# A change to a kernel

A Trainium2 kernel in Tile. Each change is traced through the code before it is run; then its result is given, and at the end why.

## The inputs

From the reference program:

~~~python
D_MODEL = 1024
BATCH = 1
SEQ = 256
DEPTH = 1
N_HEADS = 8
HEAD_DIM = D_MODEL // N_HEADS
ATTN_WIDTH = N_HEADS * HEAD_DIM
CONV_WIDTH = D_MODEL
CONV_KERNEL = 31
MOBA_BLOCK = 256
MOBA_TOPK = 3
Q_CHUNK = 64
D_FF = -(-8 * D_MODEL // (3 * 256)) * 256
EPS = 1e-6
IN_SPLITS = (CONV_WIDTH, CONV_WIDTH, ATTN_WIDTH, ATTN_WIDTH, ATTN_WIDTH, D_MODEL, D_MODEL)
IN_WIDTH = sum(IN_SPLITS)
kernel_name = 'hybrid_conformer_conv_moba_swiglu'
_first_inputs = setup_inputs
_narrow_inputs = setup_inputs
_drawn_inputs = setup_inputs
def setup_inputs(seed: int = 0) -> dict:
    key = jax.random.key(seed)
    ks = jax.random.split(key, 20)
    f32 = jnp.float32
    def nrm(k, shape, fan_in):
        return jax.random.normal(k, shape, f32) * (fan_in ** -0.5)
    def gain(k, shape):
        return 1.0 + 0.01 * jax.random.normal(k, shape, f32)
    def bias(k, shape):
        return 0.01 * jax.random.normal(k, shape, f32)
    return {
        'x': jax.random.normal(ks[0], (BATCH, SEQ, D_MODEL), f32),
        'norm1_g': gain(ks[1], (DEPTH, D_MODEL)),
        'w_in': nrm(ks[2], (DEPTH, D_MODEL, IN_WIDTH), D_MODEL),
        'dw_w': nrm(ks[3], (DEPTH, CONV_KERNEL, CONV_WIDTH), CONV_KERNEL),
        'dw_b': bias(ks[4], (DEPTH, CONV_WIDTH)),
        'conv_ln_g': gain(ks[5], (DEPTH, CONV_WIDTH)),
        'conv_ln_b': bias(ks[6], (DEPTH, CONV_WIDTH)),
        'w_conv_out': nrm(ks[7], (DEPTH, CONV_WIDTH, D_MODEL), CONV_WIDTH),
        'q_norm_g': gain(ks[8], (DEPTH, HEAD_DIM)),
        'k_norm_g': gain(ks[9], (DEPTH, HEAD_DIM)),
        'w_attn_out': nrm(ks[10], (DEPTH, ATTN_WIDTH, D_MODEL), ATTN_WIDTH),
        'w_out': nrm(ks[11], (DEPTH, D_MODEL, D_MODEL), D_MODEL),
        'norm2_g': gain(ks[12], (DEPTH, D_MODEL)),
        'w_ffn_gate': nrm(ks[13], (DEPTH, D_MODEL, D_FF), D_MODEL),
        'w_ffn_up': nrm(ks[14], (DEPTH, D_MODEL, D_FF), D_MODEL),
        'w_ffn_down': nrm(ks[15], (DEPTH, D_FF, D_MODEL), D_FF),
    }
def setup_inputs(seed=0):
    import zlib
    import numpy as np
    out = dict(_first_inputs(seed))
    spreads = {}
    factors = {'norm1_g': 8.0,
     'dw_b': 7.615,
     'conv_ln_g': 8.0,
     'conv_ln_b': 8.0,
     'q_norm_g': 8.0,
     'k_norm_g': 8.0,
     'norm2_g': 8.0}
    for name, (base, spread) in spreads.items():
        noise = np.random.default_rng([zlib.crc32(name.encode()), seed]).standard_normal(out[name].shape)
        drawn = base * np.exp(spread * noise) if base else spread * noise
        out[name] = __import__('jax').numpy.asarray(drawn.astype(out[name].dtype))
    for name, factor in factors.items():
        out[name] = (out[name] * factor).astype(out[name].dtype)
    return out
def setup_inputs(seed=0):
    out = dict(_narrow_inputs(seed))
    wider = {'dw_b': 4.81, 'conv_ln_g': 7.59, 'conv_ln_b': 7.52, 'norm2_g': 4.64}
    for name, times in wider.items():
        mean = out[name].mean()
        out[name] = (mean + times * (out[name] - mean)).astype(out[name].dtype)
    return out
def setup_inputs(seed=0):
    import zlib
    import numpy as np
    out = dict(_drawn_inputs(seed))
    spreads = {}
    factors = {}
    for name, (base, spread) in spreads.items():
        noise = np.random.default_rng([zlib.crc32(name.encode()), seed]).standard_normal(out[name].shape)
        drawn = base * np.exp(spread * noise) if base else spread * noise
        out[name] = __import__('jax').numpy.asarray(drawn.astype(out[name].dtype))
    for name, factor in factors.items():
        out[name] = (out[name] * factor).astype(out[name].dtype)
    return out
~~~

## The kernel

This version passes the check below. Lines that stand in the diff are not repeated here, as marked.

~~~python
from collections import defaultdict
from contextlib import ExitStack
import concourse.bass as bass
import concourse.tile as tile
from concourse import mybir
from concourse.masks import make_identity
from concourse._compat import with_exitstack
F32 = mybir.dt.float32
F32R = mybir.dt.float32r
BF16 = mybir.dt.bfloat16
AF = mybir.ActivationFunctionType
ALU = mybir.AluOpType
PSUM = bass.MemoryType.PSUM
P = 128
D = 1024
S = 256
T = S // P
H = 8
KC = 31
FF = 2816
KD = D // P
# ... lines 22 to 27 stand in the diff
C_DB, C_LG, C_LB, C_G2 = (KD * i for i in range(4))
# ... lines 29 to 85 stand in the diff
            at["dma"] += 1
    def on_pool(i):
        return POOL_FROM <= i < POOL_TO and i % POOL_EVERY == POOL_EVERY - 1
# ... lines 89 to 96 stand in the diff
                if i == 0:
                    split_x(part.start)
                nc.scalar.copy(hi[i][:, part, :], r[:, part, :])
                eng.tensor_sub(lo[i][:, part, :], r[:, part, :], hi[i][:, part, :].bitcast(F32))
            at["split"] += 1
    def pair(name):
        return (
# ... lines 104 to 133 stand in the diff
    nc.gpsimd.memset(mone, -1.0)
    dist = cst.tile([P, 3, P], F32, name="dist")
    for b, base in ((0, 0), (1, -P), (2, 0)):
        nc.gpsimd.iota(dist[:, b, :], pattern=[[1, P]], base=base, channel_multiplier=-1,
                       allow_small_or_imprecise_dtypes=True)
    for b in (0, 2):
        nc.gpsimd.affine_select(out=dist[:, b, :], in_=dist[:, b, :], compare_op=ALU.is_ge, fill=-BIG,
                                base=0, pattern=[[-1, P]], channel_multiplier=1)
# ... lines 142 to 183 stand in the diff
            load["turn"] += 1
            ch = live[load["turn"] % len(live)]
            conv_tap(ch)
# ... lines 187 to 231 stand in the diff
        for t in range(T):
            for j in range(2):
                nc.tensor.transpose(tr[:, t, j * P : (j + 1) * P], cacc[2 * p + j][:, t * P : (t + 1) * P], ident)
# ... lines 235 to 241 stand in the diff
            nc.vector.bn_aggr(mv[:, t, :], bst[:, t])
        rsqrt_mean(lr, mv[:, :, 1], 1, T)
        for t in range(T):
            nc.vector.tensor_scalar(yt[0][:, t, :], yt[0][:, t, :], mv[:, t, 0:1], lr[:, t : t + 1],
                                    op0=ALU.subtract, op1=ALU.mult)
    def norm_back(k2):
        if not yT:
            yT[0] = pair("y")
        yh, yl = yT[0]
        tr = bank(f"yb{k2}", 2, S)
        sl = sm.tile([P, 2, S], F32, tag="u", name=f"sl{k2}")
        for j in range(2):
            for t in range(T):
                nc.tensor.transpose(tr[:, j, t * P : (t + 1) * P],
                                    yt[0][:, t, (k2 + j) * P : (k2 + j + 1) * P], ident)
        for j in range(2):
            k = k2 + j
            nc.scalar.activation(sl[:, j, :], tr[:, j, :], AF.Silu, bias=prm[:, C_LB + k : C_LB + k + 1],
                                 scale=prm[:, C_LG + k : C_LG + k + 1])
        nc.scalar.copy(yh[:, k2 : k2 + 2, :], sl)
        nc.vector.tensor_sub(yl[:, k2 : k2 + 2, :], sl, yh[:, k2 : k2 + 2, :].bitcast(F32))
    vs = {}
    qk = {}
    def normed(name, b):
        def done(slot, acc):
            st = {}
            def squares(t):
                if t == 0:
# ... lines 270 to 283 stand in the diff
                o = qk[name, b]
                for h in range(4):
                    nc.scalar.activation(o[:, t, h * P : (h + 1) * P], acc[t][:, h * P : (h + 1) * P], AF.Copy,
                                         scale=st["m"][:, t, h : h + 1])
            late[slot + 1].append(lambda: squares(0))
            late[slot + 2].append(lambda: squares(1))
            late[slot + 2].append(root)
            late[slot + 3].append(lambda: scale(0))
            pre[slot + 4].append(lambda: scale(1))
        return done
    def v_done(b):
        def done(slot, acc):
# ... lines 296 to 306 stand in the diff
        vh = slice(h * P, (h + 1) * P)
        halves = ((0, slice(0, 1)), (1, slice(1, 3)))
        s = {}
        def turn():
            tq = bank(f"tq{h}", 4, P)
# ... lines 312 to 323 stand in the diff
            nc.tensor.matmul(s["sc"][:, 1:3, :], s["q"][:, P:], s["k"], start=True, stop=True)
            most()
        def most():
            s["nmx"] = sm.tile([P, T], F32, tag="nmx", name=f"nmx{h}")
            for t, b in halves:
                nc.vector.tensor_tensor_reduce(s["bias"][:, b, :], s["sc"][:, b, :], s["bias"][:, b, :], scale=-1.0,
# ... lines 330 to 336 stand in the diff
                                     accum_out=den[:, t : t + 1])
            nc.gpsimd.tensor_tensor(den, den, mone, op=ALU.pow)
        def divide():
            for t, b in halves:
                nc.scalar.activation(s["p"][:, b, :], s["p"][:, b, :], AF.Copy, scale=s["den"][:, t : t + 1])
        def turn_p():
# ... lines 343 to 349 stand in the diff
                aoT[0] = pair("ao")
            pv = bank(f"pv{h}", S)
            nc.tensor.matmul(pv, vs[0][:, 0, vh], s["pT"][:, 0:2, :], start=True, stop=False)
            nc.tensor.matmul(pv[:, P:], vs[0][:, 1, vh], s["pT"][:, 2, :], start=False, stop=True)
            nc.scalar.copy(aoT[0][0][:, h, :], pv)
            nc.vector.tensor_sub(aoT[0][1][:, h, :], pv, aoT[0][0][:, h, :].bitcast(F32))
        for i in (first, slot, slot + 4, slot + 5):
            busy[i] += 1
        pe_side[first] += 0.45
        pe_side[slot] += 0.65
        pe_side[slot + 4] += 0.35
        pe_side[slot + 5] += 0.65
        dve_side[slot] += 0.7
        dve_side[slot + 5] += 0.35
        jobs[first].append(turn)
        jobs[slot].append(score)
        pre[slot + 2].append(expo)
# ... lines 367 to 505 stand in the diff
    def between(i, part):
        if i == 0:
            load_x(part.start, part.stop)
            if part.stop == G:
                load_x(2, 4)
# ... lines 511 to 619 stand in the diff
    feed, args = {}, []
    for name, a in arrays.items():
# ... lines 622 to 629 stand in the diff
~~~

## The check

Each version is built for the chip and then run in the instruction-level simulator with its race detector on. The run must end, and the outputs must be finite and agree with the reference within bounds. A version can fail by a data race, a semaphore race, a deadlock, NaN or inf, wrong values, a read of memory that it has not written, or a refusal by the build. The simulator fills memory that was never written with NaN and refuses most reads of bytes that still belong to an earlier tile. Tile gives a tile its slot at its first write; tiles of one tag take their slots in the order in which the code first writes them, while other ready work may be reordered; a deadlock over slots is found when the kernel is built.

## Change 1, to the kernel above

~~~diff
--- before.py
+++ after.py
@@ -22,6 +22,7 @@
 KF = FF // P
 CW = 512
 G = 2
+U = 8
 EPS = 1e-6
 BIG = 1e30
 N_DW = KD * KC
@@ -29,57 +30,62 @@
 C_QG = 4 * KD
 C_KG = C_QG + 1
 C_DW = C_KG + 1
-N_PAR = C_DW + N_DW
+N_PAR = 384
 RAW_BUFS = 5
-POOL_FROM, POOL_TO = 12, 60
+POOL_FROM, POOL_TO = 10, 58
 POOL_EVERY = 2
-SPL_BUFS = 8
-AHEAD = 6
+SPL_BUFS = 7
+AHEAD = 5
+RAW_CONV = 3
+RAW_FF = 3
+N_FROM = 6
 HEAD_STEP = ((0, 3, 6, 9), (0, 3, 5, 7))
-SLOT = 2.6
-LOW_PART = 1.14
-TAP = 0.4
-TAP_ALONE = 0.53
+SLOT = 2.75
+LOW_PART = 1.28
+TAP = 0.39
+TAP_ALONE = 0.45
 LAG = 1.0
-REFILL = 2
 WARM = 8
 TABLE_SLOT = 57
-class Chunk:
-    def __init__(self, name, w, lhs, nk, done):
-        self.name, self.w, self.lhs, self.nk, self.done = name, w, lhs, nk, done
+class Rows:
+    def __init__(self, name, w, act, nk, done):
+        self.name, self.w, self.act, self.nk, self.done = name, w, act, nk, done
+        self.acc = None
+class Cols:
+    def __init__(self, name, w, act, nk, done):
+        self.name, self.w, self.act, self.nk, self.done = name, w, act, nk, done
         self.acc = None
 @with_exitstack
-def hybrid_block(ctx: ExitStack, tc: tile.TileContext, x, xT, par, w_in, w_co, w_ao, w_o, w_gu, w_dn, out):
+def hybrid_block(ctx: ExitStack, tc: tile.TileContext, xT, par, w_cv, w_qkv, w_g, w_co, w_ao, w_o, w_gu, w_dn, out):
     nc = tc.nc
-    cst = ctx.enter_context(tc.tile_pool(name="cst", bufs=1))
     wp = ctx.enter_context(tc.tile_pool(name="wp", bufs=1))
     t8 = ctx.enter_context(tc.tile_pool(name="t8", bufs=2))
+    cst = ctx.enter_context(tc.tile_pool(name="cst", bufs=1))
     sm = ctx.enter_context(tc.tile_pool(name="sm", bufs=2))
     ps = ctx.enter_context(tc.tile_pool(name="ps", bufs=1, space=PSUM))
     early = ctx.enter_context(ExitStack())
     ea = early.enter_context(tc.tile_pool(name="ea", bufs=1))
     ctx.enter_context(tc.manual_schedule())
     def bank(name, *shape):
-        return ps.tile([P, *shape], F32, tag="tr", bufs=2, name=name)
+        return ps.tile([P, *shape], F32, tag="tr", bufs=4, name=name)
     slots = []
     pre, jobs, post, late = (defaultdict(list) for _ in range(4))
     busy = defaultdict(int)
     pe_side, dve_side = defaultdict(float), defaultdict(float)
-    def add(*chunks):
-        n = chunks[0].nk // G
-        parts = [range(n)] if len(chunks) == 1 else [range(n // 2), range(n // 2, n)]
-        for part in parts:
-            for c in chunks:
-                slots.extend((c, g) for g in part)
+    def add(c):
+        n = c.nk // G if isinstance(c, Rows) else c.w.shape[0]
+        slots.extend((c, g) for g in range(n))
     raw, hi, lo = {}, {}, {}
     at = {"dma": 0, "split": 0}
+    def shape_of(i):
+        return (G, CW) if isinstance(slots[i][0], Rows) else (U, P)
     def parts(i):
-        return [slice(j, j + 1) for j in range(G)] if i < 3 else [slice(0, G)]
+        return [slice(j, j + 1) for j in range(G)] if i < 3 else [slice(None)]
     def stream_dma(upto):
         while at["dma"] < min(upto, len(slots)):
             i = at["dma"]
             c, g = slots[i]
-            raw[i] = wp.tile([P, G, CW], F32, tag="raw", bufs=RAW_BUFS, name=f"raw{i}")
+            raw[i] = wp.tile([P, *shape_of(i)], F32, tag="raw", bufs=RAW_BUFS, name=f"raw{i}")
             for part in parts(i):
                 nc.sync.dma_start(raw[i][:, part, :], c.w[g][:, part, :])
                 between(i, part)
@@ -89,8 +95,8 @@
     def stream_split(upto):
         while at["split"] < min(upto, len(slots)):
             i = at["split"]
-            hi[i] = wp.tile([P, G, CW], F32R, tag="whi", bufs=SPL_BUFS, name=f"whi{i}")
-            lo[i] = wp.tile([P, G, CW], F32R, tag="wlo", bufs=SPL_BUFS, name=f"wlo{i}")
+            hi[i] = wp.tile([P, *shape_of(i)], F32R, tag="whi", bufs=SPL_BUFS, name=f"whi{i}")
+            lo[i] = wp.tile([P, *shape_of(i)], F32R, tag="wlo", bufs=SPL_BUFS, name=f"wlo{i}")
             r = raw.pop(i)
             eng = nc.gpsimd if on_pool(i) else nc.vector
             for part in parts(i):
@@ -104,30 +110,41 @@
             t8.tile([P, KD, S], F32R, tag="t8h", name=name + "h"),
             t8.tile([P, KD, S], F32R, tag="t8l", name=name + "l"),
         )
-    def mm3(c, i, g, t, acc=None, cols=slice(0, CW), first=0, last=None):
-        xh, xl = c.lhs()
-        acc = c.acc[t] if acc is None else acc
-        last = c.nk - 1 if last is None else last
+    def mm_rows(c, i, g, t):
+        xh, xl = c.act()
         tok = slice(t * P, (t + 1) * P)
         for j in range(G):
             k = g * G + j
-            nc.tensor.matmul(acc, xh[:, k, tok], hi[i][:, j, cols], start=(k == first), stop=False)
-            nc.tensor.matmul(acc, xl[:, k, tok], hi[i][:, j, cols], start=False, stop=False)
-            nc.tensor.matmul(acc, xh[:, k, tok], lo[i][:, j, cols], start=False, stop=(k == last))
+            nc.tensor.matmul(c.acc[t], xh[:, k, tok], hi[i][:, j, :], start=(k == 0), stop=False)
+            nc.tensor.matmul(c.acc[t], xl[:, k, tok], hi[i][:, j, :], start=False, stop=False)
+            nc.tensor.matmul(c.acc[t], xh[:, k, tok], lo[i][:, j, :], start=False, stop=(k == c.nk - 1))
+    def mm_cols(c, i, g, units, slot):
+        xh, xl = c.act()
+        for u in units:
+            n, k = divmod(g * U + u, c.nk)
+            if k == 0:
+                c.acc = ps.tile([P, S], F32, tag="mm", bufs=4, name=f"{c.name}{n}")
+            nc.tensor.matmul(c.acc, hi[i][:, u, :], xh[:, k, :], start=(k == 0), stop=False)
+            nc.tensor.matmul(c.acc, hi[i][:, u, :], xl[:, k, :], start=False, stop=False)
+            nc.tensor.matmul(c.acc, lo[i][:, u, :], xh[:, k, :], start=False, stop=(k == c.nk - 1))
+            if k == c.nk - 1:
+                c.done(slot, n, c.acc)
     prm = cst.tile([P, N_PAR], F32, name="prm")
-    xt = ea.tile([P, KD, S + 1], F32, tag="vs", name="xt")
-    xs = cst.tile([P, T, D], F32, name="xs")
+    xt = cst.tile([P, KD, S], F32, name="xt")
+    g1 = cst.tile([P, KD], F32, name="g1")
     warm = cst.tile([P, CW], BF16, name="warm")
     nc.vector.memset(warm, 0.0)
     tiny = cst.tile([P, 1], F32, name="tiny")
     def load_table(func):
         nc.scalar.activation(tiny, warm[:, :1], func)
-    load_table(AF.Sigmoid)
+    load_table(AF.Tanh)
     wps = bank("wps", CW)
     for _ in range(WARM):
         nc.tensor.matmul(wps, warm[:, :P], warm, start=True, stop=True)
     ident = cst.tile([P, P], F32, name="ident")
     make_identity(nc, ident)
+    allone = cst.tile([P, P], F32, name="allone")
+    nc.gpsimd.memset(allone, 1.0)
     mhalf = cst.tile([P, 8], F32, name="mhalf")
     nc.gpsimd.memset(mhalf, -0.5)
     mone = cst.tile([P, T], F32, name="mone")
@@ -142,42 +159,86 @@
     def rsqrt_mean(o, ss, n, width):
         nc.gpsimd.tensor_scalar(o, ss, 1.0 / n, EPS, op0=ALU.mult, op1=ALU.add)
         nc.gpsimd.tensor_tensor(o, o, mhalf[:, :width], op=ALU.pow)
-    xg, aoT, yT, mT, hT = {}, {}, {}, {}, {}
+    xg, xn, aoT, yT, mT, hT, hn = {}, {}, {}, {}, {}, {}, {}
     rstd = cst.tile([P, T], F32, name="rstd")
-    rhalf = cst.tile([P, T], F32, name="rhalf")
-    rstd2 = cst.tile([P, T], F32, name="rstd2")
     gqs = cst.tile([P, 1], F32, name="gqs")
+    row = {}
     def r1(t):
         return rstd[:, t : t + 1]
-    cacc, ca = {}, {}
+    def row_norm(which, sq):
+        def sums():
+            ss = bank(f"ss{which}", T)
+            for t in range(T):
+                nc.tensor.matmul(ss[:, t : t + 1], sq[:, t * P : (t + 1) * P], allone[:, :1], start=True, stop=True)
+            nc.vector.tensor_scalar(rstd, ss, 1.0 / D, EPS, op0=ALU.mult, op1=ALU.add)
+            nc.gpsimd.tensor_tensor(rstd, rstd, mhalf[:, :T], op=ALU.pow)
+            row["d"] = sm.tile([P, S], F32, tag="diag", bufs=1, name=f"diag{which}")
+            for t in range(T):
+                nc.gpsimd.tensor_scalar_mul(row["d"][:, t * P : (t + 1) * P], ident, r1(t))
+        def spread():
+            rb = bank(f"rb{which}", S)
+            for t in range(T):
+                nc.tensor.matmul(rb[:, t * P : (t + 1) * P], allone, row["d"][:, t * P : (t + 1) * P],
+                                 start=True, stop=True)
+            row[which] = cst.tile([P, S], F32, tag="row", bufs=1, name=f"row{which}")
+            nc.scalar.copy(row[which], rb)
+        return sums, spread
+    def normalize(src, g, to, k2, which):
+        n = sm.tile([P, 2, S], F32, tag="u", name=f"n{which}{k2}")
+        ks = slice(k2, k2 + 2)
+        for j in range(2):
+            nc.vector.scalar_tensor_tensor(n[:, j, :], src[:, k2 + j, :], g(k2 + j), row[which],
+                                           op0=ALU.mult, op1=ALU.mult)
+        nc.scalar.copy(to[0][:, ks, :], n)
+        nc.vector.tensor_sub(to[1][:, ks, :], n, to[0][:, ks, :].bitcast(F32))
+    def g1_of(k):
+        return g1[:, k : k + 1]
+    def g2_of(k):
+        return prm[:, C_G2 + k : C_G2 + k + 1]
+    cin, cacc, th = {}, {}, {}
     yt = {}
     bst = sm.tile([P, T, 4, 6], F32, bufs=1, name="bst")
     mv = sm.tile([P, T, 2], F32, bufs=1, name="mv")
     lr = sm.tile([P, T], F32, bufs=1, name="lr")
-    chains = [{"j": None, "k": 0, "next": b} for b in range(2)]
+    chains = [{"j": None, "k": 0} for _ in range(2)]
+    ready, ended = [], set()
     load = {"pe": 0.0, "dve": 0.0, "turn": 0}
-    def clear(ch):
-        j = ch["next"]
-        cv = ch["cv"] = ps.tile([P, KC - 1 + S], F32, tag=f"cv{j % 2}", bufs=1, name=f"cv{j}")
-        nc.vector.memset(cv[:, : KC - 1], 0.0)
-    def refill(ch):
-        j, cv = ch["next"], ch["cv"]
-        for t in range(T):
-            nc.tensor.transpose(cv[:, KC - 1 + t * P : KC - 1 + (t + 1) * P],
-                                ca[j // 2][:, t, (j % 2) * P : (j % 2 + 1) * P], ident)
-        cacc[j] = ea.tile([P, S], F32, tag="cacc", bufs=4, name=f"cacc{j}")
-        ch["j"], ch["k"], ch["next"] = j, 0, j + 2
+    def conv_done(slot, n, acc):
+        j, up = divmod(n, 2)
+        scaled = j < RAW_CONV
+        def gate():
+            th[j] = sm.tile([P, S], F32, tag="e0", bufs=3, name=f"th{j}")
+            src = acc
+            if scaled:
+                src = sm.tile([P, S], F32, tag="e2", name=f"cg{j}")
+                nc.vector.tensor_mul(src, acc, row["x"])
+            nc.scalar.activation(th[j], src, AF.Tanh, scale=0.5)
+        def value():
+            src = acc
+            if scaled:
+                src = sm.tile([P, S], F32, tag="e2", name=f"cu{j}")
+                nc.vector.tensor_mul(src, acc, row["x"])
+            cin[j] = ea.tile([P, KC - 1 + S], F32, tag="cin", bufs=8, name=f"cin{j}")
+            nc.gpsimd.memset(cin[j][:, : KC - 1], 0.0)
+            nc.vector.scalar_tensor_tensor(cin[j][:, KC - 1 :], th[j], 1.0, src, op0=ALU.add, op1=ALU.mult)
+            ready.append(j)
+        (pre if not scaled else late)[slot + 1].append(value if up else gate)
+        dve_side[slot + 1] += (0.48 if up else 0.0) + (0.48 if scaled else 0.0)
     def conv_tap(ch):
         j, k = ch["j"], ch["k"]
         w = prm[:, C_DW + j * KC + k : C_DW + j * KC + k + 1]
-        src = ch["cv"][:, k : k + S]
+        src = cin[j][:, k : k + S]
         if k == 0:
+            cacc[j] = ea.tile([P, S], F32, tag="cacc", bufs=4, name=f"cacc{j}")
             nc.vector.tensor_scalar(cacc[j], src, w, prm[:, C_DB + j : C_DB + j + 1], op0=ALU.mult, op1=ALU.add)
         else:
             nc.vector.scalar_tensor_tensor(cacc[j], src, w, cacc[j], op0=ALU.mult, op1=ALU.add)
         ch["k"] += 1
     def run_taps(slot, until):
         while load["dve"] + TAP <= until:
+            for ch in chains:
+                if ch["j"] is None and ready:
+                    ch["j"], ch["k"] = ready.pop(0), 0
             live = [ch for ch in chains if ch["j"] is not None]
             if not live:
                 return
@@ -187,45 +248,20 @@
             load["dve"] += TAP if len(live) > 1 else TAP_ALONE
             if ch["k"] == KC:
                 j, ch["j"] = ch["j"], None
-                want_refill(slot, ch)
-                if j % 2:
-                    last = j == KD - 1
-                    at_ = slot + 3
+                ended.add(j)
+                if j ^ 1 in ended:
+                    last = len(ended) == KD
+                    at_ = slot + 2
                     while not last and busy[at_] > 1:
                         at_ += 1
                     busy[at_] += 1
-                    jobs[at_].append(lambda p=j // 2: norm_stats(p))
+                    jobs[at_].append(lambda p=j // 2, last=last: norm_stats(p, last))
                     pe_side[at_] += 0.45
                     dve_side[at_] += 0.7
                     if last:
                         for i in range(4):
                             (post if i % 2 else jobs)[at_ + 2 + i // 2].append(lambda i=i: norm_back(2 * i))
-    def want_refill(slot, ch):
-        j = ch["next"]
-        if j < KD and j // 2 in ca:
-            clear(ch)
-            slot += REFILL
-            post[slot].append(lambda: refill(ch))
-            pe_side[slot] += 0.25
-            dve_side[slot] += 0.1
-    def conv_done(p):
-        def done(slot, acc):
-            first = slot + (2 if p == 0 else 1)
-            def gate():
-                a = ea.tile([P, T, 256], F32, tag="ca", bufs=4, name=f"ca{p}")
-                for t in range(T):
-                    sg = sm.tile([P, 256], F32, tag="e0", name=f"csg{p}{t}")
-                    nc.scalar.activation(sg, acc[t][:, :256], AF.Sigmoid, scale=r1(t))
-                    nc.vector.scalar_tensor_tensor(a[:, t, :], acc[t][:, 256:], r1(t), sg, op0=ALU.mult, op1=ALU.mult)
-                ca[p] = a
-                for ch in chains:
-                    if ch["j"] is None and ch["next"] // 2 == p:
-                        clear(ch)
-                        (jobs[first + 2] if p == 0 else post[first]).append(lambda ch=ch: refill(ch))
-            pre[first].append(gate)
-            dve_side[first] += 0.8
-        return done
-    def norm_stats(p):
+    def norm_stats(p, last):
         if not yt:
             yt[0] = ea.tile([P, T, D], F32, tag="yt", name="yt")
         tr = bank(f"ytr{p}", T, 256)
@@ -235,7 +271,7 @@
         nc.scalar.copy(yt[0][:, :, p * 256 : (p + 1) * 256], tr)
         for t in range(T):
             nc.vector.bn_stats(bst[:, t, p, :], tr[:, t, :])
-        if p == KD // 2 - 1:
+        if last:
             norm_scale()
     def norm_scale():
         for t in range(T):
@@ -270,14 +306,12 @@
                     st["sq"] = sm.tile([P, T, 4], F32, tag="sq", name="sq")
                 sq = st["sq"]
                 for h in range(4):
-                    junk = sm.tile([P, P], F32, tag="junk", name="junk")
-                    nc.scalar.activation(junk, acc[t][:, h * P : (h + 1) * P], AF.Square, scale=r1(t),
+                    junk = ea.tile([P, P], F32, tag="junk", bufs=2, name="junk")
+                    nc.scalar.activation(junk, acc[t][:, h * P : (h + 1) * P], AF.Square,
                                          accum_out=sq[:, t, h : h + 1])
             def root():
                 m = st["m"] = sm.tile([P, T, 4], F32, tag="m", name="m")
                 rsqrt_mean(m.rearrange("p t h -> p (t h)"), st["sq"].rearrange("p t h -> p (t h)"), P, 8)
-                for t in range(T):
-                    nc.gpsimd.tensor_scalar_mul(m[:, t, :], m[:, t, :], r1(t))
             def scale(t):
                 if t == 0:
                     qk[name, b] = ea.tile([P, T, CW], F32, tag=name, name=f"{name}{b}")
@@ -296,11 +330,17 @@
             def evac(t):
                 if not vs:
                     vs[0] = ea.tile([P, T, D], F32, tag="vs", name="vs")
-                nc.scalar.activation(vs[0][:, t, b * CW : (b + 1) * CW], acc[t], AF.Copy, scale=r1(t))
-            late[slot + 1].append(lambda: evac(0))
-            late[slot + 2].append(lambda: evac(1))
+                nc.scalar.activation(vs[0][:, t, b * CW : (b + 1) * CW], acc[t], AF.Copy,
+                                     scale=1.0 if b else r1(t))
+            late[slot + 1 if b else N_FROM - 1].append(lambda: evac(0))
+            late[slot + 2 if b else N_FROM].append(lambda: evac(1))
+        return done
+    def k_done(b):
+        def done(slot, acc):
+            normed("k", b)(slot, acc)
             for i in range(4):
-                head(slot + 1 + i, slot + 2 + HEAD_STEP[b][i], 4 * b + i)
+                first = slot + 5 + i
+                head(first, first + 1 + (HEAD_STEP[b][i] - i), 4 * b + i)
         return done
     def head(first, slot, h):
         hs = slice((h % 4) * P, (h % 4 + 1) * P)
@@ -312,12 +352,12 @@
             for i, n in enumerate("qk"):
                 for t in range(T):
                     nc.tensor.transpose(tq[:, 2 * i + t, :], qk[n, h // 4][:, t, hs], ident)
-            s["q"] = sm.tile([P, S], F32, tag="qT", bufs=4, name=f"qT{h}")
-            s["k"] = sm.tile([P, S], F32, tag="kT", bufs=4, name=f"kT{h}")
+            s["q"] = ea.tile([P, S], F32, tag="qT", bufs=4, name=f"qT{h}")
+            s["k"] = ea.tile([P, S], F32, tag="kT", bufs=4, name=f"kT{h}")
             nc.scalar.activation(s["q"], tq[:, 0:2, :], AF.Copy, scale=gqs)
             nc.scalar.activation(s["k"], tq[:, 2:4, :], AF.Copy, scale=prm[:, C_KG : C_KG + 1])
         def score():
-            s["bias"] = sm.tile([P, 3, P], F32, tag="bias", name=f"bias{h}")
+            s["bias"] = ea.tile([P, 3, P], F32, tag="bias", bufs=2, name=f"bias{h}")
             nc.scalar.mul(s["bias"], dist, 2.0 ** (-8.0 * (h + 1) / H))
             s["sc"] = bank(f"sc{h}", 4, P)
             nc.tensor.matmul(s["sc"][:, 0, :], s["q"][:, :P], s["k"][:, :P], start=True, stop=True)
@@ -330,7 +370,7 @@
                                                scalar=3.0e38, op0=ALU.add, op1=ALU.min,
                                                accum_out=s["nmx"][:, t : t + 1])
         def expo():
-            p = s["p"] = sm.tile([P, 3, P], F32, tag="p", name=f"p{h}")
+            p = s["p"] = ea.tile([P, 3, P], F32, tag="p", bufs=2, name=f"p{h}")
             den = s["den"] = sm.tile([P, T], F32, tag="den", name=f"den{h}")
             for t, b in halves:
                 nc.scalar.activation(p[:, b, :], s["bias"][:, b, :], AF.Exp, bias=s["nmx"][:, t : t + 1], scale=-1.0,
@@ -343,7 +383,7 @@
             tp = bank(f"tp{h}", 4, P)
             for i in range(3):
                 nc.tensor.transpose(tp[:, i, :], s["p"][:, i, :], ident)
-            s["pT"] = sm.tile([P, 3, P], F32, tag="pT", name=f"pT{h}")
+            s["pT"] = ea.tile([P, 3, P], F32, tag="pT", bufs=2, name=f"pT{h}")
             nc.scalar.copy(s["pT"], tp[:, 0:3, :])
         def values():
             if not aoT:
@@ -367,139 +407,115 @@
         pre[slot + 3].append(divide)
         jobs[slot + 4].append(turn_p)
         jobs[slot + 5].append(values)
-    sgs = ea.tile([P, 2, T, D], F32, tag="sgs", name="sgs")
+    sgs = ea.tile([P, 2, KD, S], F32, tag="sgs", name="sgs")
     mg = sgs[:, 1]
-    def gate_done(i, b):
-        def done(slot, acc):
-            def evac():
-                for t in range(T):
-                    nc.scalar.activation(sgs[:, i, t, b * CW : (b + 1) * CW], acc[t], AF.Tanh,
-                                         scale=rhalf[:, t : t + 1])
-            pre[slot + 1].append(evac)
-        return done
-    def attn_done(b):
-        cols = slice(b * CW, (b + 1) * CW)
-        def done(slot, acc):
-            def evac():
-                for t in range(T):
-                    nc.vector.scalar_tensor_tensor(mg[:, t, cols], mg[:, t, cols], 1.0, acc[t],
-                                                   op0=ALU.add, op1=ALU.mult)
+    def gate_done(slot, n, acc):
+        i, j = divmod(n, KD)
+        pre[slot + 1].append(lambda: nc.scalar.activation(sgs[:, i, j, :], acc, AF.Tanh, scale=0.5))
+    def attn_done(slot, j, acc):
+        late[slot + 1].append(lambda: nc.vector.scalar_tensor_tensor(mg[:, j, :], mg[:, j, :], 1.0, acc,
+                                                                    op0=ALU.add, op1=ALU.mult))
+        dve_side[slot + 1] += 0.48
+    def merge_done(slot, j, acc):
+        def evac():
+            if not mT:
+                mT[0] = pair("m")
+            mh, ml = mT[0]
+            u = sm.tile([P, S], F32, tag="e1", name=f"u{j}")
+            nc.vector.scalar_tensor_tensor(u, sgs[:, 0, j, :], 1.0, acc, op0=ALU.add, op1=ALU.mult)
+            nc.vector.tensor_add(u, mg[:, j, :], u)
+            nc.scalar.activation(mh[:, j, :], u, AF.Copy, scale=0.5)
+            nc.vector.scalar_tensor_tensor(ml[:, j, :], u, 0.5, mh[:, j, :].bitcast(F32),
+                                           op0=ALU.mult, op1=ALU.subtract)
+        pre[slot + 1].append(evac)
+    s2 = cst.tile([P, S], F32, name="s2")
+    def out_done(slot, j, acc):
+        def evac():
+            if not hT:
+                hT[0] = pair("h")
+            hh, hl = hT[0]
+            nc.vector.tensor_add(xt[:, j, :], xt[:, j, :], acc)
+            nc.scalar.activation(hh[:, j, :], xt[:, j, :], AF.Copy, scale=g2_of(j))
+            nc.vector.scalar_tensor_tensor(hl[:, j, :], xt[:, j, :], g2_of(j), hh[:, j, :].bitcast(F32),
+                                           op0=ALU.mult, op1=ALU.subtract)
+        def squares():
+            sq = s2 if j == 0 else sm.tile([P, S], F32, tag="e2", name=f"hsq{j}")
+            nc.scalar.activation(sq, xt[:, j, :], AF.Square)
+            if j:
+                nc.vector.tensor_add(s2, s2, sq)
+        pre[slot + 1].append(evac)
+        pre[slot + 1].append(squares)
+        if j == KD - 1:
+            sums, spread = row_norm("h", s2)
+            post[slot + 1].append(sums)
+            post[slot + 2].append(spread)
+            hn[0] = None
+            for i in range(KD // 2):
+                late[slot + 3 + i].append(lambda i=i: norm_h(i))
+    def norm_h(i):
+        if hn[0] is None:
+            hn[0] = pair("hn")
+        normalize(xt, g2_of, hn[0], 2 * i, "h")
+    ff, fs = {}, {}
+    def ffn_done(slot, n, acc):
+        j, up = divmod(n, 2)
+        scaled = j < RAW_FF
+        def gate():
+            src = acc
+            if scaled:
+                src = sm.tile([P, S], F32, tag="e2", name=f"fg{j}")
+                nc.vector.tensor_mul(src, acc, row["h"])
+            fs[j] = sm.tile([P, S], F32, tag="e0", bufs=3, name=f"fs{j}")
+            nc.scalar.activation(fs[j], src, AF.Silu)
+        def value():
+            if not ff:
+                early.close()
+                late_pool = ctx.enter_context(tc.tile_pool(name="ff", bufs=1))
+                ff[0] = (late_pool.tile([P, KF, S], F32R, name="fh"), late_pool.tile([P, KF, S], F32R, name="fl"))
+            fh, fl = ff[0]
+            src = acc
+            if scaled:
+                src = sm.tile([P, S], F32, tag="e2", name=f"fu{j}")
+                nc.vector.tensor_mul(src, acc, row["h"])
+            f = sm.tile([P, S], F32, tag="e1", name=f"f{j}")
+            nc.vector.tensor_mul(f, src, fs[j])
+            nc.scalar.copy(fh[:, j, :], f)
+            nc.vector.tensor_sub(fl[:, j, :], f, fh[:, j, :].bitcast(F32))
+        step = 3 if scaled and j == 0 else 1
+        late[slot + step].append(value if up else gate)
+    def down_done(slot, j, acc):
+        def evac():
+            o = sm.tile([P, S], F32, tag="o", name=f"o{j}")
+            nc.vector.tensor_add(o, acc, xt[:, j, :])
+            nc.sync.dma_start(out[j * P : (j + 1) * P, :], o)
+        if slot == len(slots) - 1:
+            ends.append(evac)
+        else:
             late[slot + 1].append(evac)
-        return done
-    def merge_done(b):
-        cols = slice(b * CW, (b + 1) * CW)
-        def done(slot, acc):
-            def evac():
-                for t in range(T):
-                    u = sm.tile([P, CW], F32, tag="u", name=f"u{b}{t}")
-                    nc.vector.scalar_tensor_tensor(u, sgs[:, 0, t, cols], 1.0, acc[t], op0=ALU.add, op1=ALU.mult)
-                    nc.vector.tensor_add(mg[:, t, cols], mg[:, t, cols], u)
-            def turn():
-                if not mT:
-                    mT[0] = pair("m")
-                mh, ml = mT[0]
-                for k2 in (4 * b, 4 * b + 2):
-                    tr = bank(f"mtr{k2}", 2, S)
-                    for j in range(2):
-                        for t in range(T):
-                            nc.tensor.transpose(tr[:, j, t * P : (t + 1) * P],
-                                                mg[:, t, (k2 + j) * P : (k2 + j + 1) * P], ident)
-                    nc.scalar.activation(mh[:, k2 : k2 + 2, :], tr, AF.Copy, scale=0.5)
-                    nc.vector.scalar_tensor_tensor(ml[:, k2 : k2 + 2, :], tr, 0.5, mh[:, k2 : k2 + 2, :].bitcast(F32),
-                                                   op0=ALU.mult, op1=ALU.subtract)
-            pre[slot + 1].append(evac)
-            jobs[slot + 2].append(turn)
-        return done
-    s2 = sm.tile([P, T, 2], F32, bufs=1, name="s2")
-    def out_done(b):
-        cols = slice(b * CW, (b + 1) * CW)
-        def done(slot, acc):
-            def evac():
-                for t in range(T):
-                    nc.vector.tensor_add(xs[:, t, cols], xs[:, t, cols], acc[t])
-            def turn():
-                if not hT:
-                    hT[0] = pair("h")
-                hh, hl = hT[0]
-                for k2 in (4 * b, 4 * b + 2):
-                    tr = bank(f"htr{k2}", 2, S)
-                    for j in range(2):
-                        for t in range(T):
-                            nc.tensor.transpose(tr[:, j, t * P : (t + 1) * P],
-                                                xs[:, t, (k2 + j) * P : (k2 + j + 1) * P], ident)
-                    for j in range(2):
-                        k = k2 + j
-                        g = prm[:, C_G2 + k : C_G2 + k + 1]
-                        nc.scalar.activation(hh[:, k, :], tr[:, j, :], AF.Copy, scale=g)
-                        nc.vector.scalar_tensor_tensor(hl[:, k, :], tr[:, j, :], g, hh[:, k, :].bitcast(F32),
-                                                       op0=ALU.mult, op1=ALU.subtract)
-            def squares():
-                for t in range(T):
-                    junk = sm.tile([P, CW], F32, tag="u", name="junk2")
-                    nc.scalar.activation(junk, xs[:, t, cols], AF.Square, accum_out=s2[:, t, b : b + 1])
-                if b:
-                    nc.vector.tensor_add(rstd2, s2[:, :, 0], s2[:, :, 1])
-                    rsqrt_mean(rstd2, rstd2, D, T)
-            pre[slot + 1].append(evac)
-            jobs[slot + 2].append(turn)
-            late[slot + 2].append(squares)
-        return done
-    ff = {}
-    def ffn_done(c):
-        def done(slot, acc):
-            f = {}
-            def gate():
-                for t in range(T):
-                    r = rstd2[:, t : t + 1]
-                    sg = sm.tile([P, 256], F32, tag="e0", name=f"fs{c}{t}")
-                    nc.scalar.activation(sg, acc[t][:, :256], AF.Silu, scale=r)
-                    f[t] = sm.tile([P, 256], F32, tag="e1", name=f"f{c}{t}")
-                    nc.vector.scalar_tensor_tensor(f[t], acc[t][:, 256:], r, sg, op0=ALU.mult, op1=ALU.mult)
-            def turn():
-                if not ff:
-                    early.close()
-                    late_pool = ctx.enter_context(tc.tile_pool(name="ff", bufs=1))
-                    ff[0] = (late_pool.tile([P, KF, S], F32R, name="fh"), late_pool.tile([P, KF, S], F32R, name="fl"))
-                fh, fl = ff[0]
-                k2 = slice(2 * c, 2 * c + 2)
-                tr = bank(f"ftr{c}", 2, S)
-                for j in range(2):
-                    for t in range(T):
-                        nc.tensor.transpose(tr[:, j, t * P : (t + 1) * P], f[t][:, j * P : (j + 1) * P], ident)
-                nc.scalar.copy(fh[:, k2, :], tr)
-                nc.vector.tensor_sub(fl[:, k2, :], tr, fh[:, k2, :].bitcast(F32))
-            pre[slot + 1].append(gate)
-            jobs[slot + 2].append(turn)
-        return done
-    def store(b, t, acc, cols=slice(0, CW)):
-        to = slice(b * CW + cols.start, b * CW + cols.stop)
-        o = sm.tile([P, cols.stop - cols.start], F32, tag="u", name=f"o{b}{t}{cols.start}")
-        nc.vector.tensor_add(o, acc, xs[:, t, to])
-        nc.sync.dma_start(out[t * P : (t + 1) * P, to], o)
-    def down_done(b):
-        def done(slot, acc):
-            if b == 0:
-                late[slot + 1].append(lambda: [store(b, t, acc[t]) for t in range(T)])
-        return done
-    for p in range(KD // 2):
-        add(Chunk(f"conv{p}", w_in[p], lambda: xg[0], KD, conv_done(p)))
-    for b in range(2):
-        add(Chunk(f"q{b}", w_in[4 + b], lambda: xg[0], KD, normed("q", b)))
-        add(Chunk(f"k{b}", w_in[6 + b], lambda: xg[0], KD, normed("k", b)))
-        add(Chunk(f"v{b}", w_in[8 + b], lambda: xg[0], KD, v_done(b)))
-    for i in range(2):
-        for b in range(2):
-            add(Chunk(f"g{i}{b}", w_in[10 + 2 * i + b], lambda: xg[0], KD, gate_done(i, b)))
-    for b in range(2):
-        add(Chunk(f"ao{b}", w_ao[b], lambda: aoT[0], KD, attn_done(b)))
-    add(*(Chunk(f"co{b}", w_co[b], lambda: yT[0], KD, merge_done(b)) for b in range(2)))
-    add(*(Chunk(f"wo{b}", w_o[b], lambda: mT[0], KD, out_done(b)) for b in range(2)))
-    ffn = [Chunk(f"gu{c}", w_gu[c], lambda: hT[0], KD, ffn_done(c)) for c in range(FF // 256)]
-    add(*ffn[:2])
-    for c in ffn[2:]:
-        add(c)
-    for b in range(2):
-        add(Chunk(f"dn{b}", w_dn[b], lambda: ff[0], KF, down_done(b)))
+    ends = []
+    def by_x(early_):
+        return lambda: xg[0] if early_ else xn[0]
+    def qkv(name, b, done):
+        add(Rows(f"{name}{b}", w_qkv[2 * "qkv".index(name) + b], by_x(name == "v" and b == 0), KD, done))
+    qkv("v", 0, v_done(0))
+    conv_slot = len(slots)
+    class Conv(Cols):
+        pass
+    conv = Conv("conv", w_cv, None, KD, conv_done)
+    add(conv)
+    qkv("q", 0, normed("q", 0))
+    qkv("k", 0, k_done(0))
+    qkv("v", 1, v_done(1))
+    qkv("q", 1, normed("q", 1))
+    qkv("k", 1, k_done(1))
+    add(Cols("g", w_g, by_x(False), KD, gate_done))
+    add(Cols("ao", w_ao, lambda: aoT[0], KD, attn_done))
+    add(Cols("co", w_co, lambda: yT[0], KD, merge_done))
+    add(Cols("wo", w_o, lambda: mT[0], KD, out_done))
+    gu = Cols("gu", w_gu, None, KD, ffn_done)
+    gu_slot = len(slots)
+    add(gu)
+    add(Cols("dn", w_dn, lambda: ff[0], KF, down_done))
     xg[0] = pair("xg")
     def load_x(k0, k1):
         nc.sync.dma_start(xt[:, k0:k1, :], xT[:, k0:k1, :])
@@ -511,109 +527,112 @@
         elif i < KD // 2 - 1 and part.stop == G:
             load_x(2 * i + 2, 2 * i + 4)
     def split_x(k):
-        g = xt[:, k, S:]
-        nc.scalar.activation(xg[0][0][:, k, :], xt[:, k, :S], AF.Copy, scale=g)
-        nc.vector.scalar_tensor_tensor(xg[0][1][:, k, :], xt[:, k, :S], g, xg[0][0][:, k, :].bitcast(F32),
+        nc.scalar.activation(xg[0][0][:, k, :], xt[:, k, :], AF.Copy, scale=g1_of(k))
+        nc.vector.scalar_tensor_tensor(xg[0][1][:, k, :], xt[:, k, :], g1_of(k), xg[0][0][:, k, :].bitcast(F32),
                                        op0=ALU.mult, op1=ALU.subtract)
+    nc.scalar.dma_start(g1, par[:, N_PAR : N_PAR + KD])
     stream_dma(AHEAD)
-    sq = ea.tile([P, 2, S], F32, tag="yt", name="sq0")
+    sq1 = ea.tile([P, 2, S], F32, tag="yt", name="sq1")
     def square(q):
         if q == 0:
-            nc.scalar.activation(sq, xt[:, :2, :S], AF.Square)
+            nc.scalar.activation(sq1, xt[:, :2, :], AF.Square)
             return
         s = sm.tile([P, 2, S], F32, tag="u", name=f"xsq{q}")
-        nc.scalar.activation(s, xt[:, 2 * q : 2 * q + 2, :S], AF.Square)
-        nc.gpsimd.tensor_add(sq, sq, s)
+        nc.scalar.activation(s, xt[:, 2 * q : 2 * q + 2, :], AF.Square)
+        nc.vector.tensor_add(sq1, sq1, s)
         if q == KD // 2 - 1:
-            nc.gpsimd.tensor_add(sq[:, 0, :], sq[:, 0, :], sq[:, 1, :])
-    for i in range(6):
+            nc.vector.tensor_add(sq1[:, 0, :], sq1[:, 0, :], sq1[:, 1, :])
+    for i in range(AHEAD):
         stream_split(i + 1)
         for k in (2 * i + 2, 2 * i + 3):
             if k < KD:
                 split_x(k)
-        if i >= 2:
-            square(i - 2)
-    ones = cst.tile([P, 1], F32, name="ones")
-    nc.gpsimd.memset(ones, 1.0)
-    def first_norm():
-        ss = bank("ss", T)
-        for t in range(T):
-            nc.tensor.matmul(ss[:, t : t + 1], sq[:, 0, t * P : (t + 1) * P], ones, start=True, stop=True)
-        nc.vector.tensor_scalar(rstd, ss, 1.0 / D, EPS, op0=ALU.mult, op1=ALU.add)
-        nc.gpsimd.tensor_tensor(rstd, rstd, mhalf[:, :T], op=ALU.pow)
-        nc.gpsimd.tensor_scalar_mul(rhalf, rstd, 0.5)
+        if i >= 1:
+            square(i - 1)
+    sums, spread = row_norm("x", sq1[:, 0, :])
+    post[2].append(sums)
+    jobs[4].append(spread)
+    def norm_x(i):
+        if not xn:
+            xn[0] = pair("xn")
+        normalize(xt, g1_of, xn[0], 2 * i, "x")
+    for i in range(KD // 2):
+        late[4 + i].append(lambda i=i: norm_x(i))
+    def halve():
+        nc.gpsimd.tensor_scalar_mul(prm[:, C_DW : C_DW + N_DW], prm[:, C_DW : C_DW + N_DW], 0.5)
         nc.gpsimd.tensor_scalar_mul(gqs, prm[:, C_QG : C_QG + 1], float(P) ** -0.5)
-    post[4].append(first_norm)
-    late[0].append(lambda: nc.scalar.dma_start(prm, par))
-    late[16].append(lambda: nc.scalar.dma_start(xs, x.rearrange("(t p) d -> p t d", p=P)))
+    late[0].append(lambda: nc.scalar.dma_start(prm, par[:, :N_PAR]))
+    late[3].append(halve)
     late[TABLE_SLOT].append(lambda: load_table(AF.Silu))
     n = len(slots)
-    tail = 3
-    split_k = KF - tail * G
     for slot, (c, g) in enumerate(slots):
+        if c is conv:
+            c.act = by_x((slot - conv_slot) // 2 < RAW_CONV)
+        elif c is gu:
+            c.act = (lambda: hT[0]) if (slot - gu_slot) // 2 < RAW_FF else (lambda: hn[0])
         for job in pre.pop(slot, ()):
             job()
-        if g == 0:
+        rows = isinstance(c, Rows)
+        if rows and g == 0:
             c.acc = [ps.tile([P, CW], F32, tag="mm", bufs=4, name=f"{c.name}_{t}") for t in range(T)]
-        if slot < n - tail:
-            mm3(c, slot, g, 0)
+        if rows:
+            mm_rows(c, slot, g, 0)
+        else:
+            mm_cols(c, slot, g, range(U // 2), slot)
         stream_dma(slot + AHEAD + RAW_BUFS)
         stream_split(slot + AHEAD)
         for job in jobs.pop(slot, ()):
             job()
-        if slot < n - tail:
-            mm3(c, slot, g, 1, last=split_k - 1 if c is slots[-1][0] else None)
-            if slot == n - tail - 1:
-                nc.vector.tensor_add(xs[:, 1, D - CW :], xs[:, 1, D - CW :], c.acc[1])
-            for job in post.pop(slot, ()):
-                job()
-        elif slot == n - 1:
-            for i in range(tail):
-                mm3(c, n - tail + i, g - tail + 1 + i, 0)
-            store(1, 0, c.acc[0])
-            for part in range(2):
-                cols = slice(part * CW // 2, (part + 1) * CW // 2)
-                end = bank(f"end{part}", CW // 2)
-                for i in range(tail):
-                    mm3(c, n - tail + i, g - tail + 1 + i, 1, end, cols, first=split_k)
-                store(1, 1, end, cols)
+        if rows:
+            mm_rows(c, slot, g, 1)
+        else:
+            mm_cols(c, slot, g, range(U // 2, U), slot)
+        for job in post.pop(slot, ()):
+            job()
         load["pe"] += SLOT + pe_side.get(slot, 0.0)
-        load["dve"] = max(load["dve"], load["pe"] - SLOT) + (0.0 if on_pool(slot + AHEAD) else LOW_PART) + dve_side.get(slot, 0.0)
+        load["dve"] = (max(load["dve"], load["pe"] - SLOT) + (0.0 if on_pool(slot + AHEAD) else LOW_PART)
+                       + dve_side.get(slot, 0.0))
         for job in late.pop(slot, ()):
             job()
         run_taps(slot, load["pe"] + LAG)
-        if g == c.nk // G - 1:
+        if rows and g == c.nk // G - 1:
             c.done(slot, c.acc)
+    for job in ends:
+        job()
     assert not (pre or jobs or post or late)
 def kernel(**inputs):
     import numpy as np
     import concourse.bacc as bacc
     from concourse.bass_utils import run_bass_kernel_spmd
+    def rows(w):
+        k, n = w.shape
+        return w.reshape(k // (G * P), G, P, n // CW, CW).transpose(3, 0, 2, 1, 4)
     def cols(w):
         k, n = w.shape
-        return w.reshape(k // (G * P), G, P, n // CW, CW).transpose(3, 0, 2, 1, 4)
+        w = w.reshape(k // P, P, n // P, P).transpose(2, 0, 1, 3)
+        return w.reshape(-1, U, P, P).transpose(0, 2, 1, 3)
+    def twos(a, b):
+        k, n = a.shape
+        return np.stack([a.reshape(k, n // P, P), b.reshape(k, n // P, P)], axis=2).reshape(k, 2 * n)
     def vec(v):
         return v.reshape(-1, P).T
     i = {name: np.asarray(a) for name, a in inputs.items()}
-    x = i["x"].reshape(S, D)
-    gate, up = i["w_ffn_gate"][0], i["w_ffn_up"][0]
-    gu = np.stack([gate.reshape(D, FF // 256, 256), up.reshape(D, FF // 256, 256)], axis=2).reshape(D, 2 * FF)
     dw = i["dw_w"][0].reshape(KC, KD, P).transpose(2, 1, 0).reshape(P, N_DW)
     par = np.concatenate([vec(i[n][0]) for n in (
         "dw_b", "conv_ln_g", "conv_ln_b", "norm2_g", "q_norm_g", "k_norm_g")] + [dw], axis=1)
+    par = np.concatenate([par, np.zeros((P, N_PAR - par.shape[1]), par.dtype), vec(i["norm1_g"][0])], axis=1)
     w_in = i["w_in"][0]
-    cu, cg = (w_in[:, j * D : (j + 1) * D].reshape(D, KD // 2, 256) for j in range(2))
-    conv = np.stack([cg, cu], axis=2).reshape(D, 2 * D)
-    w_in = np.concatenate([conv, w_in[:, 2 * D :]], axis=1)
+    cu, cg, q, k, v, gc, ga = (w_in[:, j * D : (j + 1) * D] for j in range(7))
     arrays = {
-        "x": x,
-        "xT": np.concatenate([x.T, i["norm1_g"].reshape(D, 1)], axis=1).reshape(KD, P, S + 1).transpose(1, 0, 2),
+        "xT": i["x"].reshape(S, D).T.reshape(KD, P, S).transpose(1, 0, 2),
         "par": par,
-        "w_in": cols(w_in),
+        "w_cv": cols(twos(cg, cu)),
+        "w_qkv": rows(np.concatenate([q, k, v], axis=1)),
+        "w_g": cols(np.concatenate([gc, ga], axis=1)),
         "w_co": cols(i["w_conv_out"][0]),
         "w_ao": cols(i["w_attn_out"][0]),
         "w_o": cols(i["w_out"][0]),
-        "w_gu": cols(gu),
+        "w_gu": cols(twos(i["w_ffn_gate"][0], i["w_ffn_up"][0])),
         "w_dn": cols(i["w_ffn_down"][0]),
     }
     nc = bacc.Bacc("TRN2", target_bir_lowering=False, num_devices=1)
@@ -622,8 +641,8 @@
         a = np.ascontiguousarray(a)
         feed[f"in_{name}"] = a
         args.append(nc.dram_tensor(f"in_{name}", a.shape, mybir.dt.from_np(a.dtype), kind="ExternalInput").ap())
-    o = nc.dram_tensor("out_0", (S, D), F32, kind="ExternalOutput").ap()
+    o = nc.dram_tensor("out_0", (D, S), F32, kind="ExternalOutput").ap()
     with tile.TileContext(nc) as tc:
         hybrid_block(tc, *args, o)
     r = run_bass_kernel_spmd(nc, [feed], core_ids=[0])
-    return r.results[0]["out_0"].reshape(1, S, D)
+    return np.ascontiguousarray(r.results[0]["out_0"].T).reshape(1, S, D)
~~~

### Trace

1. The hunks in order.
- Constants: `N_PAR = 384`, `SPL_BUFS = 7`, `AHEAD = 5`, new `U = 8`, `RAW_CONV`, `RAW_FF`, `N_FROM`.
- Pools: "cst" opens after "t8"; tag "tr" grows from 2 to 4 banks, and the "cv0"/"cv1" banks go.
- Stream: tiles are `(G, CW)` for Rows and `(U, P)` for Cols; `mm_cols` puts weights stationary.
- Norms: `row_norm`, `normalize`, new tags "row", "diag", "cin", "e2", "o"; `xt` moves to cst.
- Conv reads SBUF `cin`, not PSUM.
- Attention: "junk", "qT", "kT", "bias", "p", "pT" move from sm to ea; heads start from `k_done`.
- Gates, merges, output and FFN become column form; `out` is `(D, S)`.

2. PSUM. "tr" holds 4 banks and "mm" holds 4: 8 of 8. The largest tile is `CW` fp32, 2048 bytes, one bank. This fits exactly.

3. Slot map. v0 has nk // G = 4 slots: 0-3. Conv has 16 × 8 / 8 = 16: 4-19. q0 20-23, k0 24-27, v1 28-31, q1 32-35, k1 36-39, g 40-55, ao 56-63, co 64-71, wo 72-79, gu 80-123, dn 22 slots 124-145.

4. Do "mm" slots circulate? v0 takes two, conv slots 4 and 5 the others. Slots 6 and 7 can take v0's first, read in `late[N_FROM - 1]` = late[5], and conv 0, whose gate is late[5]; slot 8 can take v0's second, read in late[6]. FFN: slot 84 needs the bank of slot 80, read at late[83]; slot 85 can take that of 82, also read at late[83]. All readers precede.

5. Are the normalised inputs there in time? `sums` is post[2] and `spread` is jobs[4]. `norm_x` runs in late[4] to late[7], and conv first reads `xn` at slot 10, since (9 - 4) // 2 = 2 < 3. `row["x"]` is first read in late[5]. On the FFN side, `sums` is post[80], `spread` post[81], `norm_h` late[82] to late[85], and `hn` is first read at slot 86. Closed by these numbers. `halve` supplies the 0.5 of the tanh gate in late[3], before the first tap near slot 6.

6. Raw and split rings. `stream_dma(slot + 10)` writes raw slot+9, whose predecessor slot+4 was split in the previous trip. Split slot+4 needs whi slot-3, already consumed. The prologue writes 5 raw tiles into 5 buffers.

7. t8 has two buffers per tag: xg, xn, ao, y, m, h, hn. ao takes xg's bytes, and xg is last read at slot 9. y needs xn dead after slot 55. Does `norm_back` come too soon? The load model gives 248 × 0.39 = 97 for taps, about 17 for sides and about 0.64 per slot for splits, against 2.75 per slot plus about 14.5 of PE sides; by this estimate the last tap falls near slot 51, `norm_stats` near 53 and `norm_back(0)` near jobs[55]. A blocked ScalarE there leaves PE able to finish slot 55, because hi[55] is split and its accumulator is held. No cycle appears. m follows ao (dead after 63), h follows y (71), hn follows m (79).

8. Is every head in `aoT` before ao reads it? For head 7, `k_done` runs with slot 39: `first = slot + 5 + i` = 47, and `first + 1 + (HEAD_STEP[b][i] - i)` = 48 + 4 = 52. `jobs[slot + 5].append(values)` therefore writes `aoT[0][0][:, 7, :]` in jobs[57]. Yet ao's slot 56 holds all of n = 0: `divmod(g * U + u, c.nk)` gives k = 0..7, and u = 7 reads `xh[:, 7, :]` in slot 56's second half. Head 6 is written in jobs[55], in time. Head 7's rows are read before any write, on bytes that held xg. This is certain in program order, if the kernel gets as far as running.

9. Space, while ea is open, in bytes per partition.
- wp: raw 5 × 4096 = 20480; whi and wlo 2 × 7 × 4096 = 57344; sum 77824.
- t8: 4 × 8192 = 32768.
- cst: prm 1536, xt 8192, g1 32, warm 1024, tiny 4, ident 512, allone 512, mhalf 32, mone 8, dist 1536, rstd 8, gqs 4, row 1024, s2 1024; sum 15448.
- sm: diag 1024, u 4096, e0 3072, e1 2048, e2 2048, o 2048, bst 192, mv 16, lr 8, sq 64, m 64, nmx 16, den 16; sum 14712.
- ea: sgs 16384, yt 8192, cin 8 × 1144 = 9152, cacc 4096, junk 1024, q and k 8192, vs 8192, qT and kT 8192, bias, p and pT 9216; sum 72640.

Total: 77824 + 32768 + 15448 + 14712 + 72640 = 213392.

10. The Trainium skill's SBUF page gives 224 KiB active per partition less 16 KiB of descriptor scratch, about 208 KiB = 212992. The total is 400 bytes above that unpadded, and about 700 above it with every tile rounded up to 32 bytes.

11. Does the same count accept the former kernel? wp 86016, t8 32768, cst about 12670, sm about 27170, ea 53280 (xt shares "vs" at 8224): about 211900, under 212992 by roughly 1 KiB. The method agrees with the passing version. Dropping one split buffer pair saves 8192, but cin, allone, row, diag, e2, o and s2 cost more.

12. Can some of these tags be excluded from the peak? "o" is written only after `early.close()`, but sm is entered before ea and stays open, so its extent includes "o". Without those 2048 bytes the total would fit. This is the only soft point. After the close, ff needs 45056 in place of 72640, which fits.

13. Operands. GpSimd touches only prm, rstd, mhalf, ident, diag and cin in SBUF; `sums` reads the PSUM `ss` on VectorE. The two columns of `ss` each start a group in one bank, but nothing accumulates on either, so a cleared bit does no harm.

14. Weighing. Two faults stand. The SBUF sum exceeds the usable bytes, which the build would meet first. Failing that, ao's slot 56 would read head 7's part of `aoT` before jobs[57] writes it, a read of another tile's leftover bytes. The second is certain once the kernel runs; the first rests on a 400-byte margin against the stated limit. A pass is very unlikely, and the forecast is a refusal for lack of space, with the stale read as the close alternative.

Verdict before the run: the build refuses it (chance of passing: 4 in 100).

### Result

The version was refused by the build.

~~~text
ValueError: Not enough space for pool "ea" with 71 kb per partition, max_allocated=0 in MemoryType.SB. There was 70.15625 kb per partition left
  Pool allocated at kernel.py:67
  line 646, in kernel: hybrid_block(tc, *args, o)
~~~

## Trying a fix

Step 9 found it: "ea" wants 71 kb, 70.15625 is left, 864 bytes short. Sharing "e2" drops tag "o", 2048 bytes. Step 8's head 7 moves to jobs[56]. `scale(0)`, late[42] for k1, moves to pre[42].

~~~diff
--- before.py
+++ after.py
@@ -40,5 +40,5 @@
 RAW_FF = 3
 N_FROM = 6
-HEAD_STEP = ((0, 3, 6, 9), (0, 3, 5, 7))
+HEAD_STEP = ((0, 3, 6, 9), (0, 3, 5, 6))
 SLOT = 2.75
 LOW_PART = 1.28
@@ -323,5 +323,5 @@
             late[slot + 2].append(lambda: squares(1))
             late[slot + 2].append(root)
-            late[slot + 3].append(lambda: scale(0))
+            pre[slot + 3].append(lambda: scale(0))
             pre[slot + 4].append(lambda: scale(1))
         return done
@@ -486,5 +486,5 @@
     def down_done(slot, j, acc):
         def evac():
-            o = sm.tile([P, S], F32, tag="o", name=f"o{j}")
+            o = sm.tile([P, S], F32, tag="e2", name=f"o{j}")
             nc.vector.tensor_add(o, acc, xt[:, j, :])
             nc.sync.dma_start(out[j * P : (j + 1) * P, :], o)
~~~

The pool gains 2048 bytes against 864 missing. Tag "e2" is idle by the down projection. Head 7 is written in jobs[56], before the second half of slot 56 reads k = 7; its bias, p and pT buffers still come free in time. The main risk is a hidden cycle between ScalarE and TensorE around `norm_back`, whose slot follows from the load model, or wrong values in the column form that the build refusal hid. Chance of passing: 77 in 100.

The patched version passed the check.

The pass confirms that sharing "e2" frees enough of the partition; the patched version was not run on a chip. The patch cures the shortage and keeps two slots for `o`. It gives up one slot of spacing between the scores of heads 6 and 7, and `scale(0)` now comes one stage sooner after `root`. No run tested the `HEAD_STEP` or `scale(0)` hunk alone, so the `scale(0)` hunk is not proven necessary.

## Why change 1 failed

The rule is plain: pools that are open together must fit in one partition, and a pool counts every tag it holds, whenever that tag is used. The Trainium skill's SBUF page supplies the limit of roughly 208 KiB. Before the change the open pools stayed about 1 KiB below it, since `xt` shared tag "vs" and the output tile shared tag "u".

On a chip. The build refuses this version, so no program exists and nothing reaches a chip.

The trace in hindsight. The forecast was right. Steps 9 and 10 decided it, and step 12's doubt about "o" is settled by the repair: its bytes did count. The pool that opens last was left 160 bytes less than 212992 minus the padded sums, which no printed line explains.

Step 4: "All readers precede" holds for the v0, conv and FFN slots it lists. `scale(0)` reads k1's first accumulator in late[42], after slot 42's matmuls, but slot 42 of g can take the bank of slot 40, read in pre[41]. In the patched version the read of k1's first accumulator is in pre[42].

Step 5: "`row["x"]` is first read in late[5]" is false: `norm_x(0)` reads it in late[4], still after `spread` in jobs[4].

Step 6: "slot+4 was split in the previous trip" is false after slot 0: at slot 1, raw 10 follows raw 5, which is split in that same trip, after the DMA line.

Step 7's tap timing is an estimate.

Step 8's early read of head 7 was never run. In the patched version `values` for head 7 falls in jobs[56], before the second half of slot 56 reads it.

Step 13: "GpSimd touches only prm, rstd, mhalf, ident, diag and cin in SBUF" is false: it also works on the raw, hi and lo tiles where `on_pool(i)` holds, and on `den`, `mone`, `m`, `sq`, `lr`, `mv`, `gqs`, `dist` and `allone`. All of these are in SBUF, so no GpSimd operand in PSUM follows.

To carry over. When a change adds tags to pools that stay open together, sum every tag times its bufs with padding, and count a tag used only at the end if its pool opened earlier.
